# Hybrid SSM and sparse-attention layer with gated feed-forward and final norm

A Trainium2 kernel in Tile, and a series of changes to it. Each change is traced through the code, then its result is given.

The kernel walks one list of steps; most steps load a weight block by DMA, split it into a high part on ScalarE and a low remainder on VectorE, and multiply both on TensorE. In iteration `i` the loop issues loads up to step `i + LOADS`, then preps up to step `i + AHEAD`, then the step's `pre` and its products. Side work such as `attention` sits in generators on the queue `aux`, advanced by `tick` and emptied by `drain()`. Large buffers share numbered `G` tags and the tags `H0` to `H3`, and dependencies between accesses of one tile follow the order in which the code issues them. The down projection makes two passes of 1024 output columns each, mixing plain "p" groups of two steps with seven-product "s" groups of four.

## The inputs

The reference program's inputs, by name, type and shape:

~~~text
x: float32 [1, 256, 2048]
mix_norm_w: float32 [1, 2048]
w_in: float32 [1, 2048, 10320]
ssm_conv_w: float32 [1, 4, 3072]
ssm_conv_b: float32 [1, 3072]
ssm_dt_bias: float32 [1, 32]
ssm_a_log: float32 [1, 32]
ssm_d: float32 [1, 32]
ssm_norm_w: float32 [1, 2048]
cmp_pos_k: float32 [1, 32, 128]
cmp_w1_k: float32 [1, 4096, 256]
cmp_w2_k: float32 [1, 256, 128]
cmp_pos_v: float32 [1, 32, 128]
cmp_w1_v: float32 [1, 4096, 256]
cmp_w2_v: float32 [1, 256, 128]
attn_norm_w: float32 [1, 2048]
w_out: float32 [1, 4096, 2048]
ffn_norm_w: float32 [1, 2048]
w_up: float32 [1, 2048, 11264]
ffn_conv_w: float32 [1, 3, 11264]
ffn_conv_b: float32 [1, 11264]
w_down: float32 [1, 5632, 2048]
final_norm_w: float32 [2048]
~~~

## The kernel

This version passes the check below. Parts that the changes do not touch are left out, as marked.

~~~python
import math
from collections import deque
from contextlib import ExitStack
import concourse.bass as bass
import concourse.tile as tile
from concourse import mybir
from concourse.masks import make_identity
from concourse._compat import with_exitstack
F32 = mybir.dt.float32
F32R = mybir.dt.float32r
AF = mybir.ActivationFunctionType
ALU = mybir.AluOpType
AX = mybir.AxisListType
P = 128
D = 2048
L = 256
NT = 2
DFF = 5632
NK = D // P
NH = 16
NG = 4
NCMP = 15
NHID = 256
NSH = 32
EPS = 1e-6
AHEAD, LOADS, WARM, FILL = 3, 7, 7, 2
RAWS, SPLITS, LATE = 4, 4, 4
R_SSM = 1.75
RATE = {"b": 2, "c": 2, "dt": 2, "x": 2, "ck": 1, "cv": 1, "q": 1.55, "z": 1.55}
PLAN = "b0 b1 c0 c1 x0 dt x1 x2 x3 x4 x5 x6 x7 kc0 kc1 vc0 vc1 ks0+ks1|ck vs kw0+kw1|cv vw " \
       "q0 q1 q2 q3 z0 z1 q4 q5 z2 z3 q6 q7 z4 z5 z6 z7"
WAIT = {"bc": 7, "xdt": 6, "dt": 9, "x1": 2}
NEG = -1e30
SCALE = 128 ** -0.5
C_Z, C_XS, C_B, C_C, C_DT, C_Q = 0, 2048, 4096, 4608, 5120, 5152
C_KC, C_VC, C_KS, C_VS, C_KW, C_VW, C_GL = 7200, 7712, 8224, 8736, 9248, 9760, 10272
# ... lines 37 to 43 left out
):
# ... lines 45 to 47 left out
    const = ctx.enter_context(tc.tile_pool(name="const", bufs=1))
    gp = ctx.enter_context(tc.tile_pool(name="gp", bufs=1))
    stage = ctx.enter_context(tc.tile_pool(name="stage", bufs=3))
    tmp = ctx.enter_context(tc.tile_pool(name="tmp", bufs=2))
    low = ctx.enter_context(tc.tile_pool(name="low", bufs=1))
    mmp = ctx.enter_context(tc.tile_pool(name="mmp", bufs=4, space=bass.MemoryType.PSUM))
    auxp = ctx.enter_context(tc.tile_pool(name="auxp", bufs=4, space=bass.MemoryType.PSUM))
    dram = ctx.enter_context(tc.tile_pool(name="dram", bufs=1, space=bass.MemoryType.DRAM))
    def big(slot, shape, dtype, name):
        return gp.tile(shape, dtype, tag=f"G{slot}", name=name)
    def wide(slot, shape, dtype, name):
        return gp.tile(shape, dtype, tag=f"H{slot}", name=name)
    def mm_bank():
        return mmp.tile([P, 512], F32, tag="mm", name="mm")
    def aux_bank():
        return auxp.tile([P, 512], F32, tag="aux", name="aux")
    def t256(tag, bufs=2):
        return tmp.tile([P, L], F32, tag=tag, name=tag, bufs=bufs)
    class Pinned:
        def __init__(self, eng, always=False):
            self.eng, self.always = eng, always
        def __getattr__(self, name):
            fn = getattr(self.eng, name)
            if not (pin or self.always):
                return fn
            return lambda *a, **kw: tc.keep_in_program_order(fn(*a, **kw))
    pin = []
    V, A, T, S = Pinned(nc.vector), Pinned(nc.scalar), Pinned(nc.tensor, True), Pinned(nc.sync)
    def split(hi, lo, src):
        A.activation(hi, src, AF.Copy)
        V.tensor_tensor(lo, src, hi.bitcast(F32), op=ALU.subtract)
    def split_scaled(hi, lo, src, col):
        A.activation(hi, src, AF.Copy, scale=col)
        V.scalar_tensor_tensor(lo, src, col, hi.bitcast(F32), op0=ALU.mult, op1=ALU.subtract)
# ... lines 82 to 84 left out
    def load_xin(q):
        xt = big(16 + q, [P, NT, 512], F32, f"x_{q}")
        nc.sync.dma_start(xt, x.rearrange("(t p) c -> p t c", p=P)[:, :, q * 512:(q + 1) * 512])
        xin.append(xt)
# ... lines 89 to 91 left out
    ident = const.tile([P, P], F32, name="ident")
    make_identity(nc, ident)
    sqrt_set = const.tile([P, 1], F32, name="sqrt_set")
    V.memset(sqrt_set, 1.0)
    eps_t = const.tile([P, 1], F32, name="eps_t")
    V.memset(eps_t, EPS)
    tri = const.tile([P, P], F32, name="tri")
    nc.gpsimd.memset(tri, 1.0)
    nc.gpsimd.affine_select(tri, tri, pattern=[[1, P]], compare_op=ALU.is_ge, fill=0.0, base=0, channel_multiplier=-1)
    t31 = const.tile([P, 1], F32, name="t31")
# ... lines 102 to 104 left out
    for t in range(NT):
        ns = t + 1
        d_ = const.tile([P, 16 + 256 * ns], F32, name=f"dm{t}")
# ... lines 108 to 115 left out
    ones = const.tile([P, 1], F32, name="ones")
    nc.gpsimd.memset(ones, 1.0)
    def load_sqrt(src):
        A.activation(sqrt_set, src, AF.Sqrt)
    load_sqrt(sqrt_set)
    def rsqrt_parts(ssq, n, name, more=None):
        v = const.tile([P, n], F32, name=f"{name}_v")
        r = const.tile([P, n], F32, name=f"{name}_r")
        q = const.tile([P, n], F32, name=f"{name}_q")
# ... lines 125 to 134 left out
    def rsqrt_mean(ssq, n, name):
        r, q = rsqrt_parts(ssq, n, name)
        V.tensor_tensor(r, r, q, op=ALU.mult)
        return r
    small = lambda tag: gp.tile([P, 4, 3], F32, tag=tag, name=tag)
# ... lines 140 to 142 left out
    gp.tile([P, 16], F32, tag="pad", name="gpad")
    hcat = lambda k: hc[k // 4][:, k % 4]
    mixc = const.tile([P, NK], F32, name="mixc")
    def warm_up(n):
        warm = aux_bank()
        for i in range(n):
            T.matmul(warm[:, 0:P], warm_t, warm_t, start=True, stop=True)
    def mix_columns():
        ps = aux_bank()
        T.transpose(ps[:, 0:NK], mrow, ident[0:NK, 0:NK])
        V.tensor_copy(mixc, ps[:, 0:NK])
    xpart = const.tile([P, NT, 4], F32, name="xpart")
    const.tile([P, 8], F32, name="pad")
    r1, r1bc = [], []
    def square_x(qs):
        for q in qs:
            sq = big(30, [P, 512], F32, "xsqa")
            A.activation(sq, xin[q][:, 0], AF.Square, accum_out=xpart[:, 0, q:q + 1])
            x_ = xin[q][:, 1]
            sq = big(31, [P, 512], F32, "xsqv")
            V.scalar_tensor_tensor(sq, x_, 1.0, x_, op0=ALU.mult, op1=ALU.mult, accum_out=xpart[:, 1, q:q + 1])
    def root_x():
        tot = const.tile([P, NT], F32, name="xss")
        V.tensor_reduce(tot, xpart, axis=AX.X, op=ALU.add)
        r1.append(rsqrt_mean(tot, NT, "r1"))
    def spread_root():
        ps = aux_bank()
        for t in range(NT):
            T.matmul(ps[:, t * P:(t + 1) * P], r1[0][:, t:t + 1].to_broadcast([P, P]), ident, start=True, stop=True)
        r1bc.append(t256("gate", 2))
        V.tensor_copy(r1bc[0], ps[:, 0:256])
# ... lines 174 to 180 left out
    prm = const.tile([P, 584], F32, name="prm")
    O_CW, O_CB, O_SN, O_AN, O_FN, O_PK, O_PV, O_FW, O_FB = 0, 96, 120, 136, 152, 168, 200, 232, 496
    pcol = lambda i: prm[:, i:i + 1]
    dtb = const.tile([NSH, 1], F32, name="dtb")
    nA = const.tile([NSH, 1], F32, name="nA")
    drow = const.tile([P, NSH], F32, name="drow")
    dcol = const.tile([P, NK], F32, name="dcol")
# ... lines 188 to 231 left out
    def drain():
        while aux:
            tick(1)
    def exhaust(gen):
        for _ in gen:
            pass
# ... lines 238 to 243 left out
    def interleave(a, b):
        for s_, t_ in zip(a, b):
            steps.extend((s_, t_))
    class Step:
        pass
    SHIFT = {"hi": 0, "lo": 6}
    halves_ = {key: stage.tile([P, SPLITS * 1024 + SHIFT[key]], F32R, tag=key, name="w" + key, bufs=1)
               for key in ("hi", "lo")}
    edge = {}
    def half_buf(key, s):
        c = s.at % SPLITS * 1024 + (SHIFT[key] if s.shifted else 0)
        return halves_[key][:, c:c + 1024]
# ... lines 256 to 262 left out
    def add_chunk(pieces, nk, ncol, mm, post=None, ticks=2, pre=None):
        kh = nk // 2
        for hf in range(2):
            s = Step()
            def load(hf=hf, s=s):
                raw = stage.tile([P, 1024], F32, tag="raw", name="raw", bufs=RAWS)
                s.raw = raw[:, :kh * ncol].rearrange("p (k c) -> p k c", k=kh)
                for dst, src in pieces(s.raw, hf * kh, kh):
                    S.dma_start(dst, src)
# ... lines 272 to 281 left out
            def prep_lo(s=s):
                lo = half_buf("lo", s)
                lv = lo[:, :kh * ncol].rearrange("p (k c) -> p k c", k=kh)
                V.tensor_tensor(lv, s.raw, s.w[0].bitcast(F32), op=ALU.subtract)
                s.w.append(lv)
# ... lines 287 to 293 left out
            steps.append(s)
    def chan_pair(src, k_of, evac, nk=NK, ticks=2, pre=None):
        st = {}
        for kk in range(0, nk, 8):
# ... lines 298 to 311 left out
            def post():
                for c in range(2):
                    evac(c, st["ps"][c])
            add_chunk(lambda rv, k0, n, kk=kk: [(rv, src[(kk + k0) * P:(kk + k0 + n) * P, :].rearrange("(k p) c -> p k c", p=P))],
                      8, 256, mm, post if kk + 8 == nk else None, ticks, pre if kk == 0 else None)
    def rooted(ps, root, scale=None, out_=None):
        u = t256("u") if out_ is None else out_
        if scale is None:
# ... lines 320 to 340 left out
            def post():
                for t in range(NT):
                    evac(t, st["ps"][t])
# ... lines 344 to 346 left out
    tokp = const.tile([P, NT, 112], F32, name="tokp")
# ... lines 348 to 350 left out
    acum_d = dram.tile([NSH, L], F32, name="acum_d")
# ... lines 352 to 406 left out
    def dt_post():
        ps = dst["ps"]
        u = big(33, [P, L], F32, "t80")
        V.tensor_tensor(u[0:80], ps, r1bc[0][0:80], op=ALU.mult)
        aux.append(dt_softplus(u))
    def dt_job():
        add_chunk(lambda rv, k0, n: [(rv[:, :, 0:32], w_in[k0 * P:(k0 + n) * P, C_DT:C_DT + 32].rearrange("(k p) c -> p k c", p=P)),
                              (rv[:, :, 32:80], w_in[k0 * P:(k0 + n) * P, C_GL:C_GL + 48].rearrange("(k p) c -> p k c", p=P))],
                  16, 80, dt_mm, dt_post)
    def join_x(ps, scale=None, out_=None):
        return rooted(ps, r1bc[0], scale, out_)
    def conv_ssm(ps, i):
# ... lines 419 to 427 left out
    def pause(n):
        for _ in range(n):
            yield
# ... lines 431 to 450 left out
        def evac(c, ps):
            g = g0 + c
            acc = conv_ssm(ps, 16 + which * 4 + g)
            A.activation(acc, acc, AF.Silu)
            split(bc[g][:, which, 0], bc[g][:, which, 1], acc)
            if which == 1 and c == 1:
                aux.append(cb_pair(g0))
# ... lines 458 to 512 left out
        def evac(c, ps):
            i = pr * 2 + c
            acc = conv_ssm(ps, i)
            if i % 4 == 0:
                xs.append(big(8 + i // 4, [P, 4, L], F32, f"xs{i // 4}"))
            A.activation(xs[i // 4][:, i % 4], acc, AF.Silu)
            if i % 4 == 3:
                ssm_gens.append(make_xdt(i // 4))
                aux.append(ssm_gens[-1])
            if i == 15:
                ssm_gens.append(ssm_heads())
                aux.append(ssm_gens[-1])
# ... lines 525 to 530 left out
        def evac(c, ps):
            g = g0 + c
            if g == 0:
                kcv[which] = big(31 + which, [P, NG, L], F32, f"kcv{which}")
            join_x(ps, out_=kcv[which][:, g])
            if g == 3:
                kv_done.append(which)
                if which == 0 or 0 in cmp_done:
                    queue_blocks(which)
        return evac
    blk = [None] * 4
    def queue_blocks(which):
        blk_gen.append(blocks(which))
        aux.appendleft(blk_gen[which])
    def blocks(which):
        pos = O_PK if which == 0 else O_PV
        kv = kcv[which].rearrange("p g (m b) -> p b g m", b=16)
        for qd in range(4):
            bt = big(12 + qd, [P, 8, 2, 60], F32R, f"blk{which}{qd}")
            blk[qd] = bt
            bf = tmp.tile([P, 512], F32, tag="w512", name="blkf", bufs=1)[:, 0:480].rearrange("p (b r) -> p b r", b=8)
# ... lines 552 to 558 left out
        def evac(c, ps):
            g = g0 + c
            if kcat[g] is None:
                kt = big(20 + g, [P, 2, 544], F32R, f"kcat{g}")
                V.memset(kt[:, :, 15:16].bitcast(F32), 0.0)
                kcat[g] = kt
            u = join_x(ps).rearrange("p (s k) -> p s k", s=2)
            dv_ = [kcat[g][:, hl, 16:528].rearrange("p (s b k) -> p s b k", s=2, b=2)[:, :, b] for hl in range(2)]
            split(dv_[0], dv_[1], u)
# ... lines 568 to 584 left out
            def post():
                aux.appendleft(cmp_tail(which, st["ps"]))
                cmp_done.append(which)
                if which == 0 and 1 in kv_done:
                    queue_blocks(1)
            add_chunk(lambda rv, k0, n, qd=qd: [(rv, w1v[:, qd * 8 + k0:qd * 8 + k0 + n, :])], 8, 256, mm,
                      post if qd == 3 else None, ticks, (lambda: exhaust(blk_gen[which])) if qd == 0 else None)
    def thrice(v):
        return v.unsqueeze(2).to_broadcast([P, v.shape[1], 3, NCMP])
    def places(v):
        return v.rearrange("p a (i k) -> p a i k", i=3)[:, :, :, 0:NCMP]
    def cmp_tail(which, ps1):
        w2 = tmp.tile([P, 2, P], F32, tag="w2", name="w2", bufs=1)
# ... lines 598 to 643 left out
        def evac(t, ps):
            if b == 0 and t == 0:
                for g_ in ssm_gens:
                    exhaust(g_)
            vt = big(16 + 2 * b + t, [P, 2, 512], F32R, f"v{b}{t}")
            split_scaled(vt[:, 0], vt[:, 1], ps, r1[0][:, t:t + 1])
            vv[b, t] = vt
# ... lines 651 to 653 left out
    yat = [None] * NG
    asq = [None]
    def attention(g):
        q = [qp[2 * g], qp[2 * g + 1]]
        p0 = big(29, [P, 4, 272], F32, "p0")
        p1 = [big(27 + i, [P, 2, 544], F32, f"p1{i}") for i in range(2)]
        nm = [low.tile([P, 4, 3], F32, tag="nm0", name="nm0"), small("nm1")]
        sm = [small("sm0"), small("sm1")]
        slope = [2.0 ** (-0.5 * (4 * g + h + 1)) for h in range(4)]
        def scores(t, h):
            qh = q[h // 2][:, h % 2, :, t * P:(t + 1) * P]
            dstp = p0[:, h] if t == 0 else p1[h // 2][:, h % 2]
            for lo_, n in ((0, 272), (272, 256))[:t + 1]:
                ps = aux_bank()
                kh, kl = kcat[g][:, 0, lo_:lo_ + n], kcat[g][:, 1, lo_:lo_ + n]
                T.matmul(ps[:, :n], qh[:, 0], kh, start=True, stop=False)
                T.matmul(ps[:, :n], qh[:, 0], kl, start=False, stop=False)
                T.matmul(ps[:, :n], qh[:, 1], kh, start=False, stop=True)
                V.scalar_tensor_tensor(dstp[:, lo_:lo_ + n], dm[t][:, lo_:lo_ + n], slope[h], ps[:, :n],
                                       op0=ALU.mult, op1=ALU.add)
        def stats(t, pt, hs):
            n = len(hs)
            o_ = nm[t][:, hs[0]:hs[0] + n]
            V.tensor_reduce(o_[:, :, 0], pt[:, :, 0:16], axis=AX.X, op=ALU.max, negate=True)
            if t == 0:
                V.tensor_reduce(o_[:, :, 1:3], pt[:, :, 16:272].rearrange("p h (b k) -> p h b k", b=2),
                                axis=AX.X, op=ALU.max, negate=True)
            else:
                for i in range(n):
                    V.tensor_reduce(o_[:, i, 1:3], pt[:, i, 16:528].rearrange("p (s b k) -> p b s k", s=2, b=2),
                                    axis=AX.XY, op=ALU.max, negate=True)
        def exps(t, h):
            pt = p0[:, h] if t == 0 else p1[h // 2][:, h % 2]
            for b in range(3):
                if b == 0:
                    v_ = pt[:, 0:16]
                elif t == 0:
                    v_ = pt[:, 16 + (b - 1) * P:16 + b * P]
                else:
                    v_ = pt[:, 16:528].rearrange("p (s b k) -> p s b k", s=2, b=2)[:, :, b - 1]
                A.activation(v_, v_, AF.Exp, bias=nm[t][:, h, b:b + 1], accum_out=sm[t][:, h, b:b + 1])
        def norm(t, pt, hs):
            n = len(hs)
            f = sm[t][:, hs[0]:hs[0] + n]
            h0 = 4 * g + hs[0]
            V.reciprocal(f, f)
            V.tensor_tensor(f, f, gates[:, t].rearrange("p (b h) -> p h b", b=3)[:, h0:h0 + n], op=ALU.mult)
            if t == 0:
                v_ = pt[:, :, 16:272].rearrange("p h (b k) -> p h b k", b=2)
                V.tensor_tensor(v_, v_, f[:, :, 1:3].unsqueeze(3).to_broadcast([P, n, 2, P]), op=ALU.mult)
            else:
                for i in range(n):
                    v_ = pt[:, i, 16:528].rearrange("p (s b k) -> p s b k", s=2, b=2)
                    V.tensor_tensor(v_, v_, f[:, i, 1:3].unsqueeze(1).unsqueeze(3).to_broadcast([P, 2, 2, P]),
                                    op=ALU.mult)
        ptn = [0]
        pc = [None, None]
        def place_cmp(t):
            pc[t] = tmp.tile([P, 512], F32, tag="w512", name="pc", bufs=1)[:, 0:384].rearrange("p (h k) -> p h k", h=4)
            V.memset(pc[t], 0.0)
            for h0, src in ((0, p0),) if t == 0 else ((0, p1[0]), (2, p1[1])):
                n = src.shape[1]
                V.tensor_tensor(places(pc[t][:, h0:h0 + n]), thrice(src[:, :, 0:NCMP]),
                                sm[t][:, h0:h0 + n, 0:1].unsqueeze(3).to_broadcast([P, n, 3, NCMP]), op=ALU.mult)
        def trans(t, blk_):
            lo_ = 16 + (blk_ - 1) * P
            ps = aux_bank()
            for h in range(4):
                pt = p0[:, h] if t == 0 else p1[h // 2][:, h % 2]
                if blk_ == 0:
                    T.transpose(ps[0:96, h * P:(h + 1) * P], pc[t][:, h], ident)
                else:
                    T.transpose(ps[:, h * P:(h + 1) * P], pt[:, lo_:lo_ + P], ident)
            r = big(30 + ptn[0] % 3, [P, 2, 512], F32R, "pt")
            ptn[0] += 1
            if blk_ == 0:
                A.activation(r[0:96, 0], ps[0:96], AF.Copy)
                V.tensor_tensor(r[32:64, 0], ps[32:64], r[32:64, 0].bitcast(F32), op=ALU.subtract)
            else:
                split(r[:, 0], r[:, 1], ps)
            return r
        def pv(po, t, blk_, r, first, last):
            gs = slice(g * P, (g + 1) * P)
            if blk_ == 0:
                T.matmul(po, vcmp[0][0:96, gs], r[0:96, 0], start=first, stop=last)
                return
            vt = vv[(blk_ - 1) % 2, (blk_ - 1) // 2]
            vh, vl = vt[:, 0, gs], vt[:, 1, gs]
            T.matmul(po, vh, r[:, 0], start=first, stop=False)
            T.matmul(po, vl, r[:, 0], start=False, stop=False)
            T.matmul(po, vh, r[:, 1], start=False, stop=last)
        def finish(po, t):
            pov = po.rearrange("p (h q) -> p h q", h=4)
            A.activation(yat[g][:, :, t * P:(t + 1) * P], pov, AF.Copy)
            sq = tmp.tile([P, 512], F32, tag="w512", name="asqt", bufs=1)
            A.activation(sq, po, AF.Square)
            acc = asq[0][:, t * P:(t + 1) * P]
            sv = sq.rearrange("p (h q) -> p q h", h=4)
            if g == 0:
                V.tensor_reduce(acc, sv, axis=AX.X, op=ALU.add)
            else:
                rd = t256("acc")[:, 0:P]
                V.tensor_reduce(rd, sv, axis=AX.X, op=ALU.add)
                V.tensor_tensor(acc, acc, rd, op=ALU.add)
# ... lines 758 to 761 left out
        for h in range(4):
            scores(1, h)
            exps(0, h)
            if h == 3:
                scored.add(g)
            yield
        norm(0, p0, range(4))
        stats(1, p1[0], [0, 1])
        yield
        exps(1, 0)
        place_cmp(0)
        stats(1, p1[1], [2, 3])
        yield
        exps(1, 1)
        exps(1, 2)
        yield
        norm(1, p1[0], [0, 1])
        if g == 0:
            asq[0] = t256("asq", 1)
        yat[g] = big(12 + g, [P, 4, L], F32, f"yat{g}")
        held = deque()
        def turn(t, blk_):
            held.append((t, blk_, trans(t, blk_)))
        def product():
            t, blk_, r = held.popleft()
            first = blk_ == 1
            if first:
                pos[t] = aux_bank()
            pv(pos[t], t, blk_, r, first, blk_ == 0)
            if blk_ == 0:
                finish(pos[t], t)
        pos = [None, None]
        turn(0, 1)
        exps(1, 3)
        yield
        turn(0, 2)
        norm(1, p1[1], [2, 3])
        yield
        for t, blk_ in ((0, 0), (1, 1), (1, 2), (1, 3), (1, 4), (1, 0)):
            turn(t, blk_)
            product()
            if (t, blk_) == (1, 2):
                place_cmp(1)
            yield
        product()
        yield
        yield
        product()
        yield
    def q_evac(pr):
        def evac(c, ps):
            if c == 0:
                if pr >= 3:
                    while (pr - 3) // 2 not in scored:
                        tick(1)
                qp[pr] = big(24 + pr % 3, [P, 2, 2, L], F32R, "qp")
            u = join_x(ps, scale=SCALE)
            split(qp[pr][:, c, 0], qp[pr][:, c, 1], u)
            if pr % 2 == 1 and c == 1:
                aux.append(attention(pr // 2))
        return evac
    ssq = [None]
    def z_evac(pr):
        def evac(c, ps):
            i = pr * 2 + c
            u = join_x(ps)
            s_ = t256("acc")
            A.activation(s_, u, AF.Silu)
            y = xs[i // 4][:, i % 4]
            V.tensor_tensor(y, y, s_, op=ALU.mult)
            if i == 0:
                ssq[0] = t256("bc1", 1)
                A.activation(ssq[0], y, AF.Square)
            else:
                A.activation(s_, y, AF.Square)
                V.tensor_tensor(ssq[0], ssq[0], s_, op=ALU.add)
# ... lines 838 to 844 left out
    def job(word):
# ... lines 846 to 848 left out
        elif word in ("vs", "vw"):
            b = 0 if word == "vs" else 1
            c0 = (C_VS, C_VW)[b]
            tok_group(w_in[:, c0:c0 + 512], NK, hcat, v_evac(b), ticks=rate)
        elif word in ("ck", "cv"):
            cmp_job(0 if word == "ck" else 1, cmp_w1_k if word == "ck" else cmp_w1_v, rate)
        else:
            c0, evac = pair_of[word[:-1]]
            pr = int(word[-1])
            chan_pair(w_in[:, c0 + pr * 256:c0 + (pr + 1) * 256], hcat, evac(pr), ticks=rate)
    for group in PLAN.split():
        sides = [[capture(job, w) for w in side.split("+")] for side in group.split("|")]
# ... lines 861 to 864 left out
    ys = [None] * 16
    ycat = lambda k: ys[k // 2][:, k % 2]
    rr = {}
    def token_rsqrt(sq, name):
        ps = aux_bank()
        for t in range(NT):
            T.matmul(ps[:, t:t + 1], sq(t), ones[:, 0:1], start=True, stop=True)
        return rsqrt_mean(ps[:, 0:2], 2, name)
    def split_attn():
        for k in range(16):
            if k % 2 == 0:
                ys[k // 2] = big(16 + k // 2, [P, 2, 2, L], F32R, f"ya{k}")
            split_scaled(ycat(k)[:, 0], ycat(k)[:, 1], yat[k // 4][:, k % 4], pcol(O_AN + k))
            if k % 2 == 1:
                yield
    def split_ssm():
        for k in range(16):
            if k % 2 == 0:
                ys[8 + k // 2] = big(24 + k // 2, [P, 2, 2, L], F32R, f"ys{k}")
            split_scaled(ycat(16 + k)[:, 0], ycat(16 + k)[:, 1], xs[k // 4][:, k % 4], pcol(O_SN + k))
            if k % 2 == 1:
                yield
            if k == 7:
                rr["a"] = token_rsqrt(lambda t: asq[0][:, t * P:(t + 1) * P], "ra")
                yield
        rr["s"] = token_rsqrt(lambda t: ssq[0][:, t * P:(t + 1) * P], "rs")
        yield
    x1 = [None] * 4
    xsq = const.tile([P, NT, 4], F32, name="xsqs")
    hc2 = [None] * 4
    hcat2 = lambda k: hc2[k // 4][:, k % 4]
    def transpose_x1(c):
        yield from pause(WAIT["x1"])
        for kk in range(4):
            k = 4 * c + kk
            if kk == 0:
                hc2[c] = wide(c, [P, 4, 2, L], F32R, f"hcatf{c}")
            ps = aux_bank()
            for t in range(NT):
                T.transpose(ps[:, t * P:(t + 1) * P], x1[c][:, t, kk * P:(kk + 1) * P], ident)
            split_scaled(hcat2(k)[:, 0], hcat2(k)[:, 1], ps[:, 0:256], pcol(O_FN + k))
            yield
    def wout_evac(c, part):
        def evac(t, ps):
            sl = x1[c][:, t]
            V.scalar_tensor_tensor(sl, ps, rr[part][:, t:t + 1], sl, op0=ALU.mult, op1=ALU.add)
            if part == "s":
                jk = tmp.tile([P, 512], F32, tag="w512", name="junk", bufs=1)
                A.activation(jk, sl, AF.Square, accum_out=xsq[:, t, c:c + 1])
                if t == 1:
                    aux.append(transpose_x1(c))
                    if c == 3:
                        aux.append(spread_r2(root_x1()))
        return evac
    r2bc = [None]
    def root_x1():
        tot = const.tile([P, NT], F32, name="x1ss")
        V.tensor_reduce(tot, xsq, axis=AX.X, op=ALU.add)
        return rsqrt_mean(tot, NT, "r2")
    def spread_r2(r2):
        ps = aux_bank()
        for t in range(NT):
            T.matmul(ps[:, t * P:(t + 1) * P], r2[:, t:t + 1].to_broadcast([P, P]), ident, start=True, stop=True)
        r2bc[0] = t256("bc1", 1)
        V.tensor_copy(r2bc[0], ps[:, 0:256])
# ... lines 930 to 935 left out
    def start_wout():
        drain()
        aux.append(split_attn())
        drain()
        aux.append(split_ssm())
    steps[n_before].pre = start_wout
    def load_x(c):
        def f():
            x1[c] = big(12 + c, [P, NT, 512], F32, f"x1_{c}")
            for t in range(NT):
                nc.sync.dma_start(x1[c][:, t], x[t * P:(t + 1) * P, c * 512:(c + 1) * 512])
        return f
    for c in range(4):
        steps[n_before + 16 * c + 1].pre = load_x(c)
    steps[n_before + 7].drain_after = True
    acts = [None] * 22
    act_slots = [8, 9, 10, 11] + list(range(16, 34))
    acat = lambda k: acts[k // 2][:, k % 2]
    gl_ = {}
    def conv_ffn(ps, i, out_):
        u = rooted(ps, r2bc[0])
        A.activation(out_, u, AF.Identity, bias=pcol(O_FB + i), scale=pcol(O_FW + 176 + i))
        for j in range(1, 3):
            V.scalar_tensor_tensor(out_[:, j:], u[:, :L - j], pcol(O_FW + (2 - j) * 88 + i), out_[:, j:],
                                   op0=ALU.mult, op1=ALU.add)
    def gate_evac(pr):
        def evac(c, ps):
            if c == 0:
                drain()
            g_ = t256("gate", 2)
            conv_ffn(ps, pr * 2 + c, g_)
            A.activation(g_, g_, AF.Silu)
            gl_[c] = g_
        return evac
    def val_evac(pr):
        def evac(c, ps):
            k = pr * 2 + c
            acc = t256("acc")
            conv_ffn(ps, 44 + k, acc)
            V.tensor_tensor(acc, acc, gl_[c], op=ALU.mult)
            if c == 0:
                acts[pr] = big(act_slots[pr], [P, 2, 2, L], F32R, f"act{pr}")
            split(acat(k)[:, 0], acat(k)[:, 1], acc)
        return evac
    edge["up"] = len(steps)
    for pr in range(22):
        chan_pair(w_up[:, pr * 256:(pr + 1) * 256], hcat2, gate_evac(pr))
        chan_pair(w_up[:, DFF + pr * 256:DFF + (pr + 1) * 256], hcat2, val_evac(pr))
    steps[edge["up"] + 3].pre = drain
    fsq = const.tile([P, NT, 4], F32, name="fsq")
    fnw = []
    tqs = []
    def load_fnw():
        ft = wide(0, [P, 4, 512], F32, "fnw")
        nc.sync.dma_start(ft.rearrange("p c e -> p (c e)"), final_norm_w.partition_broadcast(P))
        fnw.append(ft)
    def prod_steps(src, np_, pr, act, banks, first, last):
        for kl in range(2):
            k = 2 * pr + kl
            def mm(hf, w, k=k, kl=kl, ids=((0, 0), (0, 1), (1, 0), (1, 1))):
                hv, lv = w
                x_ = banks["x"]
                if not x_:
                    x_.extend(banks["xb"]() for _ in range(4))
                for t, n in ids:
                    for hl in range(2):
                        T.matmul(x_[2 * t + n], act(k)[:, hl, t * P:(t + 1) * P], hv[:, n],
                                 start=(first and kl == 0 and hl == 0), stop=False)
                for t, n in ids:
                    T.matmul(x_[2 * t + n], act(k)[:, 0, t * P:(t + 1) * P], lv[:, n],
                             start=False, stop=(last and kl == 1))
            s = Step()
            def load(k=k, s=s):
                raw = stage.tile([P, 1024], F32, tag="raw", name="raw", bufs=RAWS)
                s.raw = raw.rearrange("p (n c) -> p n c", n=2)
                nc.sync.dma_start(raw, src[k * P:(k + 1) * P, np_ * 1024:(np_ + 1) * 1024])
            s.load = load
            s.prep = halves(s, lambda s=s: s.raw)
            s.mm = lambda s=s, mm=mm: mm(0, s.w)
            s.mm_ids = lambda ids, s=s, mm=mm: mm(0, s.w, ids=ids)
            s.k = k
            s.post = s.pre = None
            s.ticks = 2 - (np_ == 0 and k < 36)
            steps.append(s)
    def halves(s, src, n=2):
        def prep_hi():
            hi = half_buf("hi", s)
            hv = hi.rearrange("p (n c) -> p n c", n=2)
            A.activation(hv[:, 0:n], src()[:, 0:n], AF.Copy)
            s.w = [hv]
        def prep_lo():
            lo = half_buf("lo", s)
            lv = lo.rearrange("p (n c) -> p n c", n=2)
            V.tensor_tensor(lv[:, 0:n], src()[:, 0:n], s.w[0].bitcast(F32)[:, 0:n], op=ALU.subtract)
            s.w.append(lv)
        return prep_hi, prep_lo
    def seven_steps(src, np_, pr, parts, banks, first, last):
        st = {}
        def product(bank, a_, w, n, x_first=False):
            (hv, lv), (ah, al) = w, a_()
            kw = dict(start=False, stop=False)
            T.matmul(bank, ah, hv[:, n], start=x_first, stop=False)
            T.matmul(bank, al, hv[:, n], **kw)
            T.matmul(bank, ah, lv[:, n], start=False, stop=last and any(bank is b for b in banks["y"]))
        def y(i):
            if not banks["y"]:
                banks["y"].extend(banks["yb"]() for _ in range(4))
            return banks["y"][i]
        def mm_a(s):
            product(y(0), lambda: parts["a11"], s.w, 0, first)
            product(y(1), lambda: parts["s1"], s.w, 1, first)
        def mm_b(s):
            product(banks["x"][0], lambda: parts["a12"], s.w, 0)
            product(banks["x"][1], lambda: parts["s4"], s.w, 1)
        def mm_c(s):
            product(y(2), lambda: parts["s2"], s.w, 0, first)
            product(y(3), lambda: parts["s3"], s.w, 1, first)
        def mm_d(s):
            product(banks["x"][2], lambda: parts["a22"], s.w, 0)
        def load_row(kl):
            def load():
                raw = stage.tile([P, 1024], F32, tag="raw", name="raw", bufs=RAWS)
                st[kl] = raw.rearrange("p (n c) -> p n c", n=2)
                k = 2 * pr + kl
                nc.sync.dma_start(raw, src[k * P:(k + 1) * P, np_ * 1024:(np_ + 1) * 1024])
            return load
        def t1():
            V.tensor_tensor(st[0][:, 1], st[0][:, 1], st[0][:, 0], op=ALU.subtract)
        def t23():
            q_ = tqs[0][:, 0]
            st["q"] = q_
            V.tensor_tensor(q_[:, 0], st[1][:, 1], st[0][:, 1], op=ALU.subtract)
            V.tensor_tensor(q_[:, 1], q_[:, 0], st[0][:, 0], op=ALU.subtract)
        def t4():
            q_ = tqs[0][:, 1]
            st["r"] = q_
            V.tensor_tensor(q_[:, 0], st[1][:, 0], st["q"][:, 0], op=ALU.subtract)
        def ready():
            while "a22" not in parts:
                tick(1)
        for mm, load, pre, key, n in ((mm_a, load_row(0), t1, 0, 2), (mm_b, load_row(1), None, 1, 2),
                                      (mm_c, None, t23, "q", 2), (mm_d, None, t4, "r", 1)):
            s = Step()
            s.load = load
            hl = halves(s, lambda key=key: st[key], n)
            s.prep = ((pre,) if pre else ()) + hl
            s.mm = lambda s=s, mm=mm: mm(s)
            s.post = None
            s.pre = ready if key == 0 else None
            s.ticks = 0
            steps.append(s)
    def sums(pr, places_, parts):
        at = acts[pr]
        a_ = tmp.tile([P, 512], F32, tag="w512", name="arow", bufs=1).rearrange("p (k t) -> p k t", k=2)
# ... lines 1090 to 1108 left out
        for i in range(4):
            parts[f"s{i + 1}"] = spots[i][:, 0], spots[i][:, 1]
        parts["a11"] = at[:, 0, 0, 0:P], at[:, 0, 1, 0:P]
        parts["a12"] = at[:, 1, 0, 0:P], at[:, 1, 1, 0:P]
        parts["a22"] = at[:, 1, 0, P:], at[:, 1, 1, P:]
    SEVEN = list(range(7))
    N_SEVEN = 6, 7
    parts = [{} for _ in SEVEN]
    spots = []
    def make_spots():
        for i in (2, 3):
            h_ = wide(i, [P, 2, 4, 2, P], F32R, f"sums{i}")
            spots.extend([h_[:, j]] for j in range(2))
        ones_ = [tmp.tile([P, 2, P], F32R, tag=tag, name=f"sums_{tag}", bufs=2)
                 for tag in ("rt", "u", "acc", "gate") for _ in range(2)]
        ones_.append(tmp.tile([P, 2, P], F32R, tag="bc1", name="sums_bc1", bufs=1))
        spots.extend(ones_[3 * j:3 * j + 3] for j in range(3))
    def gather(i0, i1):
        if i0 == 0:
            make_spots()
        for i in range(i0, i1):
            yield from sums(SEVEN[i], lambda i=i: spots[i], parts[i])
    def start_down():
        drain()
        tq = wide(1, [P, 2, 2, 512], F32, "tq")
        tqs.append(tq)
        aux.append(gather(0, N_SEVEN[1]))
    def merge(np_, banks):
        y_ = banks["y"]
        c0, c1 = x1[2 * np_], x1[2 * np_ + 1]
        u, v = tqs[0][:, 0, 0], tqs[0][:, 0, 1]
        add = lambda o, a, b: V.tensor_tensor(o, a, b, op=ALU.add)
        A.activation(u, y_[2], AF.Copy)
        add(c0[:, 0], y_[0], c0[:, 0])
        add(u, y_[0], u)
        yield
# ... lines 1145 to 1147 left out
        add(u, y_[3], u)
        add(c0[:, 1], c0[:, 1], u)
        yield
        add(u, y_[1], u)
        add(c1[:, 1], c1[:, 1], u)
        yield
    def square(t, c, src, col, n=512):
        jk = tmp.tile([P, 512], F32, tag="w512", name="junk", bufs=1)
        A.activation(jk[:, 0:n], src, AF.Square, accum_out=col)
    def down_evac(c):
        def evac(t, ps):
            sl = x1[c][:, t]
            V.tensor_tensor(sl, ps, sl, op=ALU.add)
            square(t, c, sl, fsq[:, t, c:c + 1])
        return evac
    def weigh():
        for c in range(2):
            for t in range(NT):
                yield
                V.tensor_tensor(x1[c][:, t], x1[c][:, t], fnw[0][:, c], op=ALU.mult)
        yield
    fpart = const.tile([P, NT], F32, name="fpart")
    fhalf = const.tile([P, 2], F32, name="fhalf")
    def partial_sums(t):
        V.tensor_reduce(fpart[:, t:t + 1], fsq[:, t, 0:3], axis=AX.X, op=ALU.add)
        V.tensor_scalar(fpart[:, t:t + 1], fpart[:, t:t + 1], 1.0 / D, EPS, op0=ALU.mult, op1=ALU.add)
    def finish_tokens(t, ssq_, more):
        v, p_, f = (const.tile([P, 1], F32, name=f"fin{n_}{t}") for n_ in "vpf")
        r_ = const.tile([P, 1], F32, name=f"finr{t}")
        A.activation(r_, ssq_, AF.Sqrt, bias=more, scale=1.0 / D)
        V.tensor_scalar(v, ssq_, 1.0 / D, more, op0=ALU.mult, op1=ALU.add)
        V.reciprocal(r_, r_)
        V.scalar_tensor_tensor(p_, r_, v, r_, op0=ALU.mult, op1=ALU.mult)
        V.scalar_tensor_tensor(f, p_, -3.0, r_, op0=ALU.add, op1=ALU.mult)
        for q, (c, c0, n) in enumerate(((2, 0, 256), (0, 0, 512), (2, 256, 256), (1, 0, 512), (3, 0, 512))):
            o_ = x1[c][:, t, c0:c0 + n]
            if c < 2:
                A.activation(o_, o_, AF.Copy, scale=f)
            else:
                V.scalar_tensor_tensor(o_, o_, f, fnw[0][:, c, c0:c0 + n], op0=ALU.mult, op1=ALU.mult)
            nc.sync.dma_start(out[t * P:(t + 1) * P, c * 512 + c0:c * 512 + c0 + n], o_)
    orders = ["ppp" + "spp" * 5 + "sppp", "pp" + "sp" + "spp" * 4 + "sp" + "sppp"]
    down = []
    n_down = edge["down"] = len(steps)
    for np_, order in enumerate(orders):
        banks = {"x": [], "y": [], "xb": aux_bank if np_ == 0 else mm_bank, "yb": mm_bank if np_ == 0 else aux_bank}
        down.append(banks)
        ns = N_SEVEN[np_]
        left = {"p": list(range(ns, 22)), "s": list(range(ns))}
        assert order.count("s") == ns and order.count("p") == 22 - ns
        for i, o in enumerate(order):
            j = left[o].pop(0)
            if o == "p":
                prod_steps(w_down, np_, j, acat, banks, i == 0, i == len(order) - 1)
            else:
                seven_steps(w_down, np_, SEVEN[j], parts[j], banks, j == 0, j == ns - 1)
                if j == ns - 1:
                    steps[-1].post = lambda np_=np_, banks=banks: aux.append(merge(np_, banks))
        if np_ == 0:
            def post0(banks=banks):
                drain()
                for t in range(NT):
                    for n_ in range(2):
                        down_evac(n_)(t, banks["x"][2 * t + n_])
            steps[-1].post = post0
            banks["n"] = len(steps)
    steps[n_down].pre = start_down
    steps[down[0]["n"]].pre = lambda: aux.append(weigh())
    steps[n_down + 2].pre = load_fnw
    steps[n_down + 36].pre = lambda: [A.activation(fnw[0][:, c], fnw[0][:, c], AF.Copy, scale=-0.5) for c in range(4)]
    steps[n_down + 64].pre = lambda: load_sqrt(fsq[:, 0, 0:1])
    last = steps[-LATE:]
    for i, s_ in enumerate(last[:-1]):
        s_.mm = (lambda s_=s_: s_.mm_ids(((0, 0), (0, 1)))) if i < 2 else (lambda s_=s_: s_.mm_ids(((0, 0),)))
    def half_of(s_, ps, cols, fresh):
        hv, lv = s_.w
        for hl in range(2):
            T.matmul(ps, acat(s_.k)[:, hl, P:2 * P], hv[:, 1, cols], start=(fresh and hl == 0 and s_ is last[0]), stop=False)
        T.matmul(ps, acat(s_.k)[:, 0, P:2 * P], lv[:, 1, cols], start=False, stop=s_ is last[-1])
    def last_mm():
        drain()
        x_ = down[1]["x"]
        last[-1].mm_ids(((0, 0),))
        down_evac(2)(0, x_[0])
# ... lines 1232 to 1239 left out
        partial_sums(1)
        more_ = down[1]["y"][0]
        sl = x1[3][:, 1]
        for s_ in last:
            half_of(s_, x_[3][:, 0:256], slice(0, 256), False)
        V.tensor_tensor(sl, x_[3], sl, op=ALU.add)
        square(1, 3, sl[:, 0:256], fhalf[:, 0:1], 256)
        more1 = const.tile([P, 1], F32, name="more1")
        V.scalar_tensor_tensor(more1, fhalf[:, 0:1], 1.0 / D, fpart[:, 1:2], op0=ALU.mult, op1=ALU.add)
        for s_ in last:
            half_of(s_, more_[:, 0:256], slice(256, 512), True)
        V.tensor_tensor(sl[:, 256:512], more_[:, 0:256], sl[:, 256:512], op=ALU.add)
        square(1, 3, sl[:, 256:512], fhalf[:, 1:2], 256)
# ... lines 1253 to 1257 left out
    def loads_to(i):
        nonlocal li
        while li < n and li <= i:
            if steps[li].load:
                steps[li].load()
            li += 1
# ... lines 1264 to 1266 left out
        loads_to(q)
    pin.append(1)
    params = load_params()
    for i, k in ((4, 4), (5, 5), (6, 14), (7, 0)):
        loads_to(i)
        for _ in range(k):
            next(params, None)
    warm_up(WARM)
    mix_columns()
    square_x((0,))
    steps[0].prep[0]()
    warm_up(FILL)
    steps[0].prep[1]()
    pi = 1
    steps[6].post, steps[3].post = steps[3].post, None
    credit = 0.0
    for i in range(n):
        loads_to(i + LOADS)
        while pi < n and pi <= i + AHEAD and i > 2:
            if steps[pi].late and pi > i + AHEAD - 1:
                break
            for f_ in steps[pi].prep:
                f_()
            pi += 1
        s = steps[i]
        if s.pre:
            s.pre()
        if i < 3:
            s.mm_pass(0)
# ... lines 1296 to 1319 left out
_INS = ['x', 'mix_norm_w', 'w_in', 'ssm_conv_w', 'ssm_conv_b', 'ssm_dt_bias', 'ssm_a_log', 'ssm_d', 'ssm_norm_w',
        'cmp_pos_k', 'cmp_w1_k', 'cmp_w2_k', 'cmp_pos_v', 'cmp_w1_v', 'cmp_w2_v', 'attn_norm_w', 'w_out',
        'ffn_norm_w', 'w_up', 'ffn_conv_w', 'ffn_conv_b', 'w_down', 'final_norm_w']
_OUTS = [((1, 256, 2048), 'float32')]
def kernel(**inputs):
# ... lines 1325 to 1331 left out
    for name in _INS:
        a = _np.ascontiguousarray(inputs[name])
        arrays[f"in_{name}_dram"] = a
        args.append(nc.dram_tensor(f"in_{name}_dram", a.shape, _mybir.dt.from_np(a.dtype), kind="ExternalInput").ap())
    for i, (shape, dtype) in enumerate(_OUTS):
        dt = _mybir.dt.from_np(_np.dtype(dtype))
        args.append(nc.dram_tensor(f"out_{i}_dram", shape, dt, kind="ExternalOutput").ap())
# ... lines 1339 to 1344 left out
~~~

## The check

Each version is built for the chip and then run in the instruction-level simulator with its race detector on. The run must end, and the outputs must be finite and agree with the reference within bounds. A version can fail by a data race (a PSUM bank conflict among them), a semaphore race, a deadlock, NaN or inf, wrong values, a read of memory that it has not written, or a refusal by the build. The simulator fills memory that was never written with NaN and refuses most reads of bytes that still belong to an earlier tile. Tile gives a tile its slot at its first write; tiles of one tag take their slots in the order in which the code first writes them, while other ready work may be reordered; a deadlock over slots is found when the kernel is built.

## Change 1, to the kernel above

~~~diff
--- before.py
+++ after.py
@@ -985,10 +985,13 @@
     fsq = const.tile([P, NT, 4], F32, name="fsq")
     fnw = []
     tqs = []
+    weight = lambda c: fnw[c // 2][:, c % 2]
     def load_fnw():
-        ft = wide(0, [P, 4, 512], F32, "fnw")
-        nc.sync.dma_start(ft.rearrange("p c e -> p (c e)"), final_norm_w.partition_broadcast(P))
-        fnw.append(ft)
+        for i in range(2):
+            ft = big(act_slots[N_SEVEN[1] + i], [P, 2, 512], F32, f"fnw{i}")
+            nc.sync.dma_start(ft.rearrange("p c e -> p (c e)"),
+                              final_norm_w[i * 1024:(i + 1) * 1024].partition_broadcast(P))
+            fnw.append(ft)
     def prod_steps(src, np_, pr, act, banks, first, last):
         for kl in range(2):
             k = 2 * pr + kl
@@ -1054,7 +1057,9 @@
             product(banks["x"][2], lambda: parts["a22"], s.w, 0)
         def load_row(kl):
             def load():
-                raw = stage.tile([P, 1024], F32, tag="raw", name="raw", bufs=RAWS)
+                if not rows_:
+                    rows_.append(wide(0, [P, 2, 1024], F32, "rows"))
+                raw = rows_[0][:, kl]
                 st[kl] = raw.rearrange("p (n c) -> p n c", n=2)
                 k = 2 * pr + kl
                 nc.sync.dma_start(raw, src[k * P:(k + 1) * P, np_ * 1024:(np_ + 1) * 1024])
@@ -1115,6 +1120,7 @@
     N_SEVEN = 6, 7
     parts = [{} for _ in SEVEN]
     spots = []
+    rows_ = []
     def make_spots():
         for i in (2, 3):
             h_ = wide(i, [P, 2, 4, 2, P], F32R, f"sums{i}")
@@ -1164,7 +1170,7 @@
         for c in range(2):
             for t in range(NT):
                 yield
-                V.tensor_tensor(x1[c][:, t], x1[c][:, t], fnw[0][:, c], op=ALU.mult)
+                V.tensor_tensor(x1[c][:, t], x1[c][:, t], weight(c), op=ALU.mult)
         yield
     fpart = const.tile([P, NT], F32, name="fpart")
     fhalf = const.tile([P, 2], F32, name="fhalf")
@@ -1184,7 +1190,7 @@
             if c < 2:
                 A.activation(o_, o_, AF.Copy, scale=f)
             else:
-                V.scalar_tensor_tensor(o_, o_, f, fnw[0][:, c, c0:c0 + n], op0=ALU.mult, op1=ALU.mult)
+                V.scalar_tensor_tensor(o_, o_, f, weight(c)[:, c0:c0 + n], op0=ALU.mult, op1=ALU.mult)
             nc.sync.dma_start(out[t * P:(t + 1) * P, c * 512 + c0:c * 512 + c0 + n], o_)
     orders = ["ppp" + "spp" * 5 + "sppp", "pp" + "sp" + "spp" * 4 + "sp" + "sppp"]
     down = []
@@ -1212,9 +1218,10 @@
             steps[-1].post = post0
             banks["n"] = len(steps)
     steps[n_down].pre = start_down
-    steps[down[0]["n"]].pre = lambda: aux.append(weigh())
-    steps[n_down + 2].pre = load_fnw
-    steps[n_down + 36].pre = lambda: [A.activation(fnw[0][:, c], fnw[0][:, c], AF.Copy, scale=-0.5) for c in range(4)]
+    second = down[0]["n"]
+    steps[second + 9].pre = load_fnw
+    steps[second + 15].pre = lambda: [A.activation(weight(c), weight(c), AF.Copy, scale=-0.5) for c in range(4)]
+    steps[second + 22].pre = lambda: aux.append(weigh())
     steps[n_down + 64].pre = lambda: load_sqrt(fsq[:, 0, 0:1])
     last = steps[-LATE:]
     for i, s_ in enumerate(last[:-1]):
~~~

The change moves the final-norm weights from the `H0` slot to two `G` tiles loaded during the second down pass, and gives `seven_steps` a single `rows` tile in `H0` for all its row loads. Two things are to be checked: whether each load into `rows_[0]` follows the earlier group's `t23` and `t4` reads, and whether `load_fnw` follows the last reads of `acts[7]` and `acts[8]`.

The second pass begins with `"pp" + "sp" + "spp" * 4`, so counted from `second` its first "s" group has steps 4 to 7 and its next one steps 10 to 13. In iteration 3 `loads_to(i + LOADS)` issues step 10's load into `rows_[0][:, 0]`. The preps of iteration 3 follow that line and only then reach step 6, whose `t23` reads `st[0][:, 1]` and `st[0][:, 0]`, the same bytes. Dependencies follow issue order, so `t23` waits for the new row and reads it. In iteration 4 the load of `rows_[0][:, 1]` likewise precedes step 7's `t4`, which reads `st[1][:, 0]`. The groups at 42 and 48 repeat this.

`act_slots[7]` and `act_slots[8]` are 19 and 20. The second pass takes `acts[7]` and `acts[8]` in steps 0 to 3, and `load_fnw` is issued at step 9, after those products, so this place holds.

The operands in `tqs[0]` thus mix rows of two groups. `mm_c` and `mm_d` multiply by them, and values in output columns 1024 to 2047 come out wrong.

Verdict: it gives wrong values.

Result: the version gave wrong values.

~~~text
output 0 (1, 256, 2048): relative error 3.157e-01 (under 2e-2 is asked for); farthest at (0, 61, 2001): 6.286422252655029 for -2.9606597423553467
~~~

## Change 2, to the kernel above

~~~diff
--- before.py
+++ after.py
@@ -779,34 +779,31 @@
         if g == 0:
             asq[0] = t256("asq", 1)
         yat[g] = big(12 + g, [P, 4, L], F32, f"yat{g}")
-        held = deque()
-        def turn(t, blk_):
-            held.append((t, blk_, trans(t, blk_)))
-        def product():
-            t, blk_, r = held.popleft()
-            first = blk_ == 1
-            if first:
-                pos[t] = aux_bank()
-            pv(pos[t], t, blk_, r, first, blk_ == 0)
-            if blk_ == 0:
-                finish(pos[t], t)
-        pos = [None, None]
-        turn(0, 1)
+        a1 = trans(0, 1)
+        exps(1, 2)
+        yield
+        a2 = trans(0, 2)
         exps(1, 3)
         yield
-        turn(0, 2)
+        po = aux_bank()
+        a0 = trans(0, 0)
         norm(1, p1[1], [2, 3])
-        yield
-        for t, blk_ in ((0, 0), (1, 1), (1, 2), (1, 3), (1, 4), (1, 0)):
-            turn(t, blk_)
-            product()
-            if (t, blk_) == (1, 2):
-                place_cmp(1)
+        pv(po, 0, 1, a1, True, False)
+        yield
+        pv(po, 0, 2, a2, False, False)
+        prev = trans(1, 1)
+        yield
+        pv(po, 0, 0, a0, False, True)
+        finish(po, 0)
+        place_cmp(1)
+        po = aux_bank()
+        for b in (2, 3, 4, 0):
+            nxt = trans(1, b)
+            pv(po, 1, b - 1 if b else 4, prev, b == 2, False)
+            prev = nxt
             yield
-        product()
-        yield
-        yield
-        product()
+        pv(po, 1, 0, prev, False, True)
+        finish(po, 1)
         yield
     def q_evac(pr):
         def evac(c, ps):
@@ -871,6 +868,8 @@
             T.matmul(ps[:, t:t + 1], sq(t), ones[:, 0:1], start=True, stop=True)
         return rsqrt_mean(ps[:, 0:2], 2, name)
     def split_attn():
+        rr["a"] = token_rsqrt(lambda t: asq[0][:, t * P:(t + 1) * P], "ra")
+        yield
         for k in range(16):
             if k % 2 == 0:
                 ys[k // 2] = big(16 + k // 2, [P, 2, 2, L], F32R, f"ya{k}")
@@ -883,9 +882,6 @@
                 ys[8 + k // 2] = big(24 + k // 2, [P, 2, 2, L], F32R, f"ys{k}")
             split_scaled(ycat(16 + k)[:, 0], ycat(16 + k)[:, 1], xs[k // 4][:, k % 4], pcol(O_SN + k))
             if k % 2 == 1:
-                yield
-            if k == 7:
-                rr["a"] = token_rsqrt(lambda t: asq[0][:, t * P:(t + 1) * P], "ra")
                 yield
         rr["s"] = token_rsqrt(lambda t: ssq[0][:, t * P:(t + 1) * P], "rs")
         yield
~~~

The change writes the tail of `attention` out as an explicit sequence of `trans` and `pv` calls without the `held` queue, and moves the `rr["a"]` computation from `split_ssm` to the start of `split_attn`. Two things are to be checked: whether each "pt" tile is consumed by its `pv` before its slot is rewritten, and whether `exps(1, h)` runs exactly once for every head.

The tags for "pt" run 30, 31, 32 in turn. `a1`, `a2` and `a0` take them in that order, and `trans(1, 1)` reuses 30 after `pv(po, 0, 1, a1, True, False)`. Slot 31 is rewritten after the `pv` of `a2`, and slot 32 after that of `a0`. In the loop each `nxt` is at least three tiles after the one it replaces, whose `pv` stands one or more turns earlier. Every "pt" tile is consumed before its slot is rewritten.

Above the rewritten part the lines `exps(1, 1)` and `exps(1, 2)` still stand before `norm(1, p1[0], [0, 1])`. The new tail issues `exps(1, 2)` again after `a1 = trans(0, 1)`. `exps` works in place, `A.activation(v_, v_, AF.Exp, ...)`, with minus the maximum m as bias. The first call leaves exp(s - m), between 0 and 1; the second writes exp(exp(s - m) - m). A key whose first exponential was 0 now lies within a factor e of the largest.

`norm(1, p1[1], [2, 3])` and the later products use these weights, so one head in four is wrong for tokens 128 to 255.

Verdict: it gives wrong values.

Result: the version gave wrong values.

~~~text
output 0 (1, 256, 2048): relative error 2.528e-01 (under 2e-2 is asked for); farthest at (0, 251, 1532): 3.6645925045013428 for -1.1427326202392578
~~~

## Change 3, to the kernel above

~~~diff
--- before.py
+++ after.py
@@ -769,11 +769,12 @@
         stats(1, p1[0], [0, 1])
         yield
         exps(1, 0)
+        exps(1, 1)
         place_cmp(0)
         stats(1, p1[1], [2, 3])
         yield
-        exps(1, 1)
         exps(1, 2)
+        exps(1, 3)
         yield
         norm(1, p1[0], [0, 1])
         if g == 0:
@@ -792,10 +793,9 @@
                 finish(pos[t], t)
         pos = [None, None]
         turn(0, 1)
-        exps(1, 3)
+        norm(1, p1[1], [2, 3])
         yield
         turn(0, 2)
-        norm(1, p1[1], [2, 3])
         yield
         for t, blk_ in ((0, 0), (1, 1), (1, 2), (1, 3), (1, 4), (1, 0)):
             turn(t, blk_)
@@ -985,10 +985,22 @@
     fsq = const.tile([P, NT, 4], F32, name="fsq")
     fnw = []
     tqs = []
+    weight = lambda c: fnw[c // 2][:, c % 2]
     def load_fnw():
-        ft = wide(0, [P, 4, 512], F32, "fnw")
-        nc.sync.dma_start(ft.rearrange("p c e -> p (c e)"), final_norm_w.partition_broadcast(P))
-        fnw.append(ft)
+        for i in range(2):
+            ft = big(act_slots[N_SEVEN[1] + i], [P, 2, 512], F32, f"fnw{i}")
+            nc.sync.dma_start(ft.rearrange("p c e -> p (c e)"),
+                              final_norm_w[i * 1024:(i + 1) * 1024].partition_broadcast(P))
+            fnw.append(ft)
+    more_raws, rows_loaded = [], [0]
+    def row_buf():
+        m = rows_loaded[0]
+        rows_loaded[0] += 1
+        if m >= LOADS and m % 3 == 2:
+            if not more_raws:
+                more_raws.append(wide(0, [P, 2, 1024], F32, "raws"))
+            return more_raws[0][:, m // 3 % 2]
+        return stage.tile([P, 1024], F32, tag="raw", name="raw", bufs=RAWS)
     def prod_steps(src, np_, pr, act, banks, first, last):
         for kl in range(2):
             k = 2 * pr + kl
@@ -1006,7 +1018,7 @@
                              start=False, stop=(last and kl == 1))
             s = Step()
             def load(k=k, s=s):
-                raw = stage.tile([P, 1024], F32, tag="raw", name="raw", bufs=RAWS)
+                raw = row_buf()
                 s.raw = raw.rearrange("p (n c) -> p n c", n=2)
                 nc.sync.dma_start(raw, src[k * P:(k + 1) * P, np_ * 1024:(np_ + 1) * 1024])
             s.load = load
@@ -1054,7 +1066,7 @@
             product(banks["x"][2], lambda: parts["a22"], s.w, 0)
         def load_row(kl):
             def load():
-                raw = stage.tile([P, 1024], F32, tag="raw", name="raw", bufs=RAWS)
+                raw = row_buf()
                 st[kl] = raw.rearrange("p (n c) -> p n c", n=2)
                 k = 2 * pr + kl
                 nc.sync.dma_start(raw, src[k * P:(k + 1) * P, np_ * 1024:(np_ + 1) * 1024])
@@ -1164,7 +1176,7 @@
         for c in range(2):
             for t in range(NT):
                 yield
-                V.tensor_tensor(x1[c][:, t], x1[c][:, t], fnw[0][:, c], op=ALU.mult)
+                V.tensor_tensor(x1[c][:, t], x1[c][:, t], weight(c), op=ALU.mult)
         yield
     fpart = const.tile([P, NT], F32, name="fpart")
     fhalf = const.tile([P, 2], F32, name="fhalf")
@@ -1184,7 +1196,7 @@
             if c < 2:
                 A.activation(o_, o_, AF.Copy, scale=f)
             else:
-                V.scalar_tensor_tensor(o_, o_, f, fnw[0][:, c, c0:c0 + n], op0=ALU.mult, op1=ALU.mult)
+                V.scalar_tensor_tensor(o_, o_, f, weight(c)[:, c0:c0 + n], op0=ALU.mult, op1=ALU.mult)
             nc.sync.dma_start(out[t * P:(t + 1) * P, c * 512 + c0:c * 512 + c0 + n], o_)
     orders = ["ppp" + "spp" * 5 + "sppp", "pp" + "sp" + "spp" * 4 + "sp" + "sppp"]
     down = []
@@ -1212,9 +1224,10 @@
             steps[-1].post = post0
             banks["n"] = len(steps)
     steps[n_down].pre = start_down
-    steps[down[0]["n"]].pre = lambda: aux.append(weigh())
-    steps[n_down + 2].pre = load_fnw
-    steps[n_down + 36].pre = lambda: [A.activation(fnw[0][:, c], fnw[0][:, c], AF.Copy, scale=-0.5) for c in range(4)]
+    second = down[0]["n"]
+    steps[second + 4].pre = load_fnw
+    steps[second + 14].pre = lambda: [A.activation(weight(c), weight(c), AF.Copy, scale=-0.5) for c in range(4)]
+    steps[second + 18].pre = lambda: aux.append(weigh())
     steps[n_down + 64].pre = lambda: load_sqrt(fsq[:, 0, 0:1])
     last = steps[-LATE:]
     for i, s_ in enumerate(last[:-1]):
@@ -1273,6 +1286,7 @@
             next(params, None)
     warm_up(WARM)
     mix_columns()
+    warm_up(2)
     square_x((0,))
     steps[0].prep[0]()
     warm_up(FILL)
~~~

The change issues the second token tile's `exps` and `norm` earlier in `attention`, moves the final-norm weights to `G` slots, sends every third later row load to `more_raws`, and adds warm-up matmuls. Two things are to be checked: whether each `more_raws[0]` half is fully read before its next load, and whether the `pre` hooks replaced at `second + 4` and `second + 18` are unneeded there.

`row_buf` sends load m to half `m // 3 % 2` when `m >= LOADS` and `m % 3 == 2`, so a half recurs six row loads later. A "p" step t reads its row only in its prep, issued in iteration t-3, or t-2 if `late`. The sixth next load belongs to step t+6 or later and is issued in iteration t-1 or later. In an "s" group at t, row 0 is last read by `t23` in the prep of t+2, issued by iteration t, and row 1 by `t4`, by t+1. `mm_c` and `mm_d` load nothing, so those halves reload for steps t+8 and t+9 or later, in iterations t+1 and t+2. Every read is issued ahead of the reload, which must wait for it.

Steps `second + 4` and `second + 18` are the `mm_a` steps of groups 0 and 2, so the replaced hook is `ready`, which only ticks until `"a22"` is in `parts`. `start_down` queued `gather(0, N_SEVEN[1])` for all seven groups, and `post0`, at step `second - 1`, opens with `drain()`. Both dictionaries are filled by then, so `ready` would do nothing. `load_fnw` also follows steps 0 to 3, where the pass reads `acts[7]` and `acts[8]`, whose slots it takes.

Verdict: it passes the check.

Result: the version passed the check.

## Change 4, on top of change 3

~~~diff
--- before.py
+++ after.py
@@ -769,7 +769,6 @@
         stats(1, p1[0], [0, 1])
         yield
         exps(1, 0)
-        exps(1, 1)
         place_cmp(0)
         stats(1, p1[1], [2, 3])
         yield
@@ -992,15 +991,6 @@
             nc.sync.dma_start(ft.rearrange("p c e -> p (c e)"),
                               final_norm_w[i * 1024:(i + 1) * 1024].partition_broadcast(P))
             fnw.append(ft)
-    more_raws, rows_loaded = [], [0]
-    def row_buf():
-        m = rows_loaded[0]
-        rows_loaded[0] += 1
-        if m >= LOADS and m % 3 == 2:
-            if not more_raws:
-                more_raws.append(wide(0, [P, 2, 1024], F32, "raws"))
-            return more_raws[0][:, m // 3 % 2]
-        return stage.tile([P, 1024], F32, tag="raw", name="raw", bufs=RAWS)
     def prod_steps(src, np_, pr, act, banks, first, last):
         for kl in range(2):
             k = 2 * pr + kl
@@ -1018,7 +1008,7 @@
                              start=False, stop=(last and kl == 1))
             s = Step()
             def load(k=k, s=s):
-                raw = row_buf()
+                raw = stage.tile([P, 1024], F32, tag="raw", name="raw", bufs=RAWS)
                 s.raw = raw.rearrange("p (n c) -> p n c", n=2)
                 nc.sync.dma_start(raw, src[k * P:(k + 1) * P, np_ * 1024:(np_ + 1) * 1024])
             s.load = load
@@ -1066,7 +1056,9 @@
             product(banks["x"][2], lambda: parts["a22"], s.w, 0)
         def load_row(kl):
             def load():
-                raw = row_buf()
+                if not rows_:
+                    rows_.append(wide(0, [P, 2, 1024], F32, "rows"))
+                raw = rows_[0][:, kl]
                 st[kl] = raw.rearrange("p (n c) -> p n c", n=2)
                 k = 2 * pr + kl
                 nc.sync.dma_start(raw, src[k * P:(k + 1) * P, np_ * 1024:(np_ + 1) * 1024])
@@ -1127,6 +1119,7 @@
     N_SEVEN = 6, 7
     parts = [{} for _ in SEVEN]
     spots = []
+    rows_ = []
     def make_spots():
         for i in (2, 3):
             h_ = wide(i, [P, 2, 4, 2, P], F32R, f"sums{i}")
@@ -1225,9 +1218,9 @@
             banks["n"] = len(steps)
     steps[n_down].pre = start_down
     second = down[0]["n"]
-    steps[second + 4].pre = load_fnw
-    steps[second + 14].pre = lambda: [A.activation(weight(c), weight(c), AF.Copy, scale=-0.5) for c in range(4)]
-    steps[second + 18].pre = lambda: aux.append(weigh())
+    steps[second + 9].pre = load_fnw
+    steps[second + 15].pre = lambda: [A.activation(weight(c), weight(c), AF.Copy, scale=-0.5) for c in range(4)]
+    steps[second + 22].pre = lambda: aux.append(weigh())
     steps[n_down + 64].pre = lambda: load_sqrt(fsq[:, 0, 0:1])
     last = steps[-LATE:]
     for i, s_ in enumerate(last[:-1]):
@@ -1286,7 +1279,6 @@
             next(params, None)
     warm_up(WARM)
     mix_columns()
-    warm_up(2)
     square_x((0,))
     steps[0].prep[0]()
     warm_up(FILL)
~~~

The change deletes an `exps(1, 1)` call, replaces `row_buf` with pool tiles plus one `rows` tile for `seven_steps`, issues the final-norm weight work later, and drops two warm-up matmuls. Two things are to be checked: whether each load into `rows_[0]` follows the earlier group's `t23` and `t4` reads, and whether `sm[1]` is written for head 1 before `norm(1, p1[0], [0, 1])`.

In the second down pass the first two "s" groups have steps 4 to 7 and 10 to 13. Step 10's load into `rows_[0][:, 0]` is issued by `loads_to(i + LOADS)` in iteration 3, ahead of that iteration's preps, which only then reach step 6 and its `t23`. So `t23` would read the next group's row, and `t4` of step 7 the next row 1. This place is faulty, but it lies in the down projection, long after `start_wout` has drained every `attention`.

`exps` fills `sm[1]` one head at a time through `accum_out=sm[t][:, h, b:b + 1]`. With the deleted line the second token tile has `exps(1, 0)`, `exps(1, 2)` and `exps(1, 3)`, and none for head 1. `norm(1, p1[0], [0, 1])` starts with `V.reciprocal(f, f)` over heads 0 and 1, six columns of which three were never written.

The first group's `attention`, g = 0, reaches this reciprocal before any down step is issued. The read of unwritten bytes of `sm[1]` is therefore met first, ahead of the mixed rows.

Verdict: it reads memory that it has not written, or goes out of bounds.

Result: the version read memory that it had not written, or went out of bounds.

~~~text
RuntimeError: Attempt to read data for sbuf tensor sm1_4118 (id: 339) accessed memory that's partially uninitialized
~~~

## Change 5, on top of change 3

~~~diff
--- before.py
+++ after.py
@@ -1225,9 +1225,9 @@
             banks["n"] = len(steps)
     steps[n_down].pre = start_down
     second = down[0]["n"]
-    steps[second + 4].pre = load_fnw
-    steps[second + 14].pre = lambda: [A.activation(weight(c), weight(c), AF.Copy, scale=-0.5) for c in range(4)]
-    steps[second + 18].pre = lambda: aux.append(weigh())
+    steps[second + 9].pre = load_fnw
+    steps[second + 15].pre = lambda: [A.activation(weight(c), weight(c), AF.Copy, scale=-0.5) for c in range(4)]
+    steps[second + 22].pre = lambda: aux.append(weigh())
     steps[n_down + 64].pre = lambda: load_sqrt(fsq[:, 0, 0:1])
     last = steps[-LATE:]
     for i, s_ in enumerate(last[:-1]):
@@ -1286,7 +1286,6 @@
             next(params, None)
     warm_up(WARM)
     mix_columns()
-    warm_up(2)
     square_x((0,))
     steps[0].prep[0]()
     warm_up(FILL)
~~~

The change moves `load_fnw`, the scaling by -0.5 and the queuing of `weigh` to later steps of the second down pass, and removes the `warm_up(2)` call. Two things are to be checked: whether `weigh` completes on `x1[0]` and `x1[1]` before `finish_tokens` scales them, and whether the steps at `second + 9`, `second + 15` and `second + 22` have no other `pre` hook that must run.

`load_fnw` is issued at `second + 9`, the scaling by -0.5 at `second + 15`, and `weigh` is queued at `second + 22`, so the weights are ready in that order. `post0`, at `second - 1`, has already drained `merge` and run `down_evac` for `x1[0]` and `x1[1]`; the second pass's `merge` takes `x1[2]` and `x1[3]`. `last_mm` opens with `drain()`, which loops until `aux` is empty, so all four products of `weigh` are issued there or earlier. `finish_tokens` needs the sums over `fsq[:, t, 0:3]`, and column 2 comes from `down_evac(2)`, issued in `last_mm` behind that drain. Its scaling follows `weigh`.

The pass lays out "pp" on steps 0 to 3, "sp" on 4 to 9, and "spp" groups from 10 and 18. Step 9 ends a "p", step 15 lies in the "pp" at 14 to 17, and step 22 begins the "pp" at 22 to 25. `prod_steps` sets `s.post = s.pre = None` for all three. The first pass has 56 steps, so `steps[n_down + 64]` is `second + 8`, a different step. No hook is lost.

Verdict: it passes the check.

Result: the version passed the check.
